# A change to a kernel

A Trainium2 kernel in raw Bass. Each change is traced through the code before it is run; then its result is given, and at the end why.

## The inputs

From the reference program:

~~~python
D_MODEL = 1024
BATCH = 1
SEQ = 512
DEPTH = 2
DEC_BATCH = 1
DEC_SEQ = 32
PAST_LEN = 1024
CHUNK = 64
Q_BLOCK = 128
MLA_HEADS = 8
MLA_D_NOPE = 64
MLA_D_ROPE = 32
MLA_D_V = 64
MLA_Q_RANK = 256
MLA_KV_RANK = 256
MLA_SCALE = (MLA_D_NOPE + MLA_D_ROPE) ** -0.5
ROPE_THETA = 10000.0
MASK_VALUE = -1e30
HG_HEADS = 4
HG_DK = 128
HG_DV = 128
LB_TINY = 1e-30
CM_CHUNK = 128
CM_GROUPS = 4
CM_WIDTH = 512
CM_GROUP_DIM = CM_WIDTH // CM_GROUPS
D_FF = -(-8 * D_MODEL // (3 * 256)) * 256
ALPHA = (2 * DEPTH) ** 0.25
BETA = (8 * DEPTH) ** -0.25
EPS = 1e-5
SPLIT_SIZES = (MLA_Q_RANK, MLA_KV_RANK, MLA_D_ROPE,
               HG_HEADS * HG_DK, HG_HEADS * HG_DK, HG_HEADS * HG_DV, HG_HEADS * HG_DV,
               CM_WIDTH, CM_WIDTH, D_MODEL, D_MODEL, D_MODEL)
D_IN = sum(SPLIT_SIZES)
kernel_name = "hybrid_mla_hgrn2_chunkmlp_stream_step"
~~~

The reference program's inputs, by name, type and shape:

~~~text
x_prompt: float32 [1, 512, 1024]
x_sample: float32 [1, 32, 1024]
cache_mla_ckv: float32 [2, 1, 1024, 256]
cache_mla_krope: float32 [2, 1, 1024, 32]
state_hgrn: float32 [2, 1, 4, 128, 128]
emb_ln_g: float32 [1024]
emb_ln_b: float32 [1024]
w_in: float32 [2, 1024, 6688]
q_norm_g: float32 [2, 256]
w_uq: float32 [2, 256, 768]
w_uk: float32 [2, 256, 8, 64]
kv_norm_g: float32 [2, 256]
w_uv: float32 [2, 256, 8, 64]
hg_lb: float32 [2, 512]
hg_norm_g: float32 [2, 4, 128]
cm_ln_g: float32 [2, 512]
cm_ln_b: float32 [2, 512]
cm_ws: float32 [2, 4, 128, 128]
cm_bs: float32 [2, 4, 128]
w_pa: float32 [2, 512, 1024]
w_pb: float32 [2, 512, 1024]
w_pc: float32 [2, 512, 1024]
w_o: float32 [2, 1024, 1024]
ln1_g: float32 [2, 1024]
ln1_b: float32 [2, 1024]
w_up: float32 [2, 1024, 5632]
w_down: float32 [2, 2816, 1024]
ln2_g: float32 [2, 1024]
ln2_b: float32 [2, 1024]
~~~

## The kernel

This version passes the check below. Parts that the changes do not touch are left out, as marked.

~~~python
from contextlib import ExitStack
import itertools
import numpy as np
import concourse.bass as bass
from concourse import mybir
F32 = mybir.dt.float32
F32R = mybir.dt.float32r
BF16 = mybir.dt.bfloat16
U8 = mybir.dt.uint8
ALU = mybir.AluOpType
ACT = mybir.ActivationFunctionType
AX = mybir.AxisListType
P = 128
DEPTH, D = 2, 1024
NP, NS = 512, 32
T = NP + NS
HALF = T // 2
PAST = 1024
KD = D // P
QR, KVR, ROPE, NOPE, HEADS, DV = 256, 256, 32, 64, 8, 64
# ... lines 21 to 30 left out
C_CKV, C_KR, C_HQ = QR, QR + KVR, QR + KVR + ROPE
C_HF, C_HI, C_HG, C_CU, C_CV, C_GATE = (C_HQ + 512 * i for i in range(1, 7))
RAW = 4
SLOT = 8 * P
U_CV, U_CU, U_HI, U_HF, U_HQ, U_HG, U_MC, U_CKV, U_CQ, U_KR = 0, 4, 8, 12, 16, 20, 24, 40, 42, 44
U_UV, U_MB, U_MA, U_WO, U_UP, U_DN, UNITS = 46, 48, 68, 84, 92, 136, 160
# ... lines 37 to 198 left out
def program(nc, A, OUT, ctx):
# ... lines 200 to 202 left out
    raw = [sb(f"raw{i}", [P, SLOT]) for i in range(RAW)]
    whi = [sb(f"whi{i}", [P, SLOT], F32R) for i in range(2)]
    wlo = [sb(f"wlo{i}", [P, SLOT], F32R) for i in range(2)]
# ... lines 206 to 210 left out
    tmp, gs = sb("tmp", [P, T]), sb("gs", [P, 2, T])
# ... lines 212 to 214 left out
    ones_d, ones_kv, ones_v = ones[:, 0, :], ones[:, 1, :], ones[:, 2, :]
# ... lines 216 to 233 left out
    ysum = at_off("ysum", 113152, [P, T])
# ... lines 235 to 239 left out
    Q, K, F = at_off("Q", 34816, [P, HH, T]), at_off("K", 43520, [P, HH, T]), at_off("F", 52224, [P, HH, T])
# ... lines 241 to 245 left out
    S = at_off("S", 101376, [P, 2, HH, P])
# ... lines 247 to 274 left out
    bank = [ring[:, 512 * i:512 * i + 512] for i in range(4)]
    PER = {
        "w_hi": UNITS, "w_lo": UNITS, "w_used": UNITS,
    }
# ... lines 279 to 295 stand in the diff
        "cv_stats": 5, "cv_var": 5, "cv_std": 1, "cv_rstd": 1, "cv_norm": 5, "cv_gain": 5, "cv_done": 5,
        "cm_wsTs0": 1, "cm_wsTs": 1, "cm_mixed": 5, "yc_hi": 1, "yc_lo": 1,
        "f_sig": 4, "f_done": 8,
        "og_sig": 4, "h_decay": 21, "h_f": 1,
# ... lines 300 to 311 left out
    def S_(name):
        if name not in sem:
            sem[name] = ctx.enter_context(nc.semaphore(name))
        return sem[name]
    def inc(name, times=1):
        used[name] = used.get(name, 0) + times
        return S_(name), (16 if name in DMA_SEMS else 1)
    def at(name, layer, k):
        assert k + BEFORE.get(name, 0) > 0 or isinstance(layer, int) and layer > 0, name
        return S_(name), layer * PER[name] + (k + BEFORE.get(name, 0))
    def x_split(layer, k):
        which, k = k // KD, k % KD
        mine = [j for j in range(KD) if (j in POOL_LO) == (k in POOL_LO)]
        return at("x_lo_pool" if k in POOL_LO else "x_lo_dve", layer, len(mine) * which + mine.index(k) + 1)
# ... lines 326 to 332 stand in the diff
    BEFORE.update({"x_hi": KD, "x_lo_pool": len(POOL_LO), "x_lo_dve": KD - len(POOL_LO)})
    PRIMED = {"vector": ("tile_free0", "tile_free1", "w_lo", "cv_var", "cv_norm", "h_lo"), "tensor": ("w_used",)}
    for names in PRIMED.values():
        for name in names:
# ... lines 337 to 339 left out
    def tile_view(t):
        return acc[t % 2][:, :].rearrange("p (b c) -> p b c", b=2)[:, :, 0:HALF]
    def flat_view(t):
        return acc[t % 2][:, 0:T].rearrange("p (b c) -> p b c", b=2)
    def wide_group(name):
# ... lines 345 to 351 stand in the diff
            return (wxh, wxl) if n % 2 else (whi[1], wlo[1])
        return whi[n % 2], wlo[n % 2]
    def prob(e, nk):
        return (pra, prb)[e // 2 % 2][:, e % 2, 0:nk]
    def prob_rows(e, nk):
        return (pta, ptb)[e // 2 % 2][:, e % 2, 0:nk]
    def two(ap):
        return ap.rearrange("p (b c) -> p b c", b=2)
    def tile_freed(name, layer, i=0, per=0):
        t = tile_at[name]
        return at(f"tile_free{t % 2}", layer, t // 2 + 1 + (per // 2) * i)
    def tile_free(name, times=1):
        return inc(f"tile_free{tile_at[name] % 2}", times)
    def group_ready(name, layer):
        return at("group_ready", layer, group_at[name] + 1)
    def group_freed(name, layer):
        g = group_at[name]
        return at(f"group_free{g % 4}", layer, g // 4 + 1)
    def group_free(name):
        return inc(f"group_free{group_at[name] % 4}")
    def gbank(name):
        return bank[group_at[name] % 4]
    def used_unit(layer, n):
        return at("w_used", layer, n + 1)
    def passed(eng, name):
        eng.sem_inc(S_(f"{name}_passed"), 1)
    def later_halves(ap, v):
        return ap.rearrange("p (b s m) -> p b s m", s=2, m=LEVELS[v - 1])[:, :, 1, :]
    w_in = A["w_in"].rearrange("l (k p) c -> l p k c", p=P)
    w_gate = A["w_in"][:, :, C_GATE:C_GATE + 3 * D].rearrange("l (k p) (g o c) -> l g o p k c", p=P, g=3, c=P)
# ... lines 382 to 387 left out
    def raw3(n, k, c, start=0):
        return raw[n % RAW][:, start:start + k * c].rearrange("p (k c) -> p k c", c=c)
# ... lines 390 to 392 left out
    def _(sp):
        def load(l, n, dst, src, i=0, per=0, first=True):
            if first:
                sp.wait_ge(*at("w_lo", l, max(n - RAW + 1, 0) + per * i))
                passed(sp, "sp")
            sp.dma_start(dst, src).then_inc(S_(f"load{n % RAW}"), 16)
        for c in (0, 2):
            sp.dma_start(xin[:, c, :], x_tiles[c]).then_inc(S_(f"xin{c}_load"), 16)
# ... lines 401 to 408 stand in the diff
            for n in range(4):
                load(l, U_HI + n, raw3(n, 2, 512), w_in[l, :, 2 * n:2 * n + 2, C_HI:C_HI + 512])
            def columns(first, col, many):
                for n in range(many):
                    load(l, first + n, raw3(first + n, KD, P), w_in[l, :, :, col + n * P:col + (n + 1) * P])
# ... lines 414 to 416 left out
            for c in range(8):
                load(l, U_MC + 2 * c, raw3(U_MC + 2 * c, KD, P), w_gate[l, 2, c])
                load(l, U_MC + 2 * c + 1, raw3(U_MC + 2 * c + 1, 4, P), w_pc[l, c])
            columns(U_CKV, C_CKV, 2)
            columns(U_CQ, 0, 2)
            for n in range(2):
                load(l, U_KR + n, raw3(U_KR + n, 4, ROPE), w_in[l, :, 4 * n:4 * n + 4, C_KR:C_KR + ROPE])
            for n in range(2):
                load(l, U_UV + n, raw[(U_UV + n) % RAW][:, 0:512], w_uv[l, n])
            for n in range(U_MB, U_MA):
                pair, c, part = unit_mb(n)
                if pair is not None:
                    load(l, n, raw3(n, 2, 2 * QD), w_uq[l, pair])
                    load(l, n, raw3(n, 2, P, 4 * QD), w_uk[l, pair], first=False)
                elif part == 0:
                    load(l, n, raw3(n, KD, P), w_gate[l, 1, c])
                else:
                    load(l, n, raw3(n, 4, P), w_pb[l, c])
            for n in range(U_MA, U_WO):
                c, part = unit_ma(n)
                if part == 0:
                    load(l, n, raw3(n, KD, P), w_gate[l, 0, c])
                else:
                    load(l, n, raw3(n, 4, P), w_pa[l, c])
            with sp.Fori(0, 2) as i:
                for j in range(4):
                    load(l, U_WO + j, raw3(U_WO + j, KD, P), w_o[l, 4 * i + j], i, 4)
            with sp.Fori(0, KF // 2) as i:
                for j in range(4):
                    load(l, U_UP + j, raw3(U_UP + j, KD, P), w_up[l, j % 2, 2 * i + j // 2], i, 4)
            for c in range(8):
# ... lines 448 to 454 stand in the diff
                sp.wait_ge(*at(f"group_free{g % 4}", DEPTH, g // 4 + 1))
                cols = slice(512 * h, 512 * h + 512)
                if c < 4:
                    sp.dma_start(OUT["y_p"][0, c * P:(c + 1) * P, cols], yout[:, c, cols]).then_inc(S_("y_out"), 16)
                else:
                    sp.dma_start(OUT["y_s"][0][:, cols], yout[96:128, 4, cols]).then_inc(S_("y_out"), 16)
        sp.wait_ge(S_("y_out"), 160)
    @block.tensor
    def _(pe):
        ngroup = [0]
        ntile = [0]
        def group(name, layer, pro=False):
            g = ngroup[0]
            ngroup[0] += 1
            group_at[name] = g
            if not (pro and g < 4):
                if pro:
                    pe.wait_ge(S_(f"group_free{g % 4}"), g // 4)
                else:
                    pe.wait_ge(*at(f"group_free{g % 4}", layer, g // 4))
            return bank[g % 4]
        def tile(name, layer, i=0, per=0):
            t = ntile[0]
            ntile[0] += 1
            tile_at[name] = t
            pe.wait_ge(*at(f"tile_free{t % 2}", layer, t // 2 + (per // 2) * i))
            return acc[t % 2]
        def unit_ready(layer, n, i=0, per=0):
            pe.wait_ge(*at("w_lo", layer, n + 1 + per * i))
        def wide(dst, n, ks, hi, lo, k0=0, start=True, stop=True, kw=P, off=0, col=0, ready=None, slot=None):
            w1, w2 = slot or (whi[n % 2], wlo[n % 2])
            last = None
            for a in range(ks):
# ... lines 488 to 490 left out
                for q, (w, x) in enumerate(((w1, hi), (w1, lo), (w2, hi))):
                    for b in range(2):
                        last = pe.matmul(dst[:, b * 512:b * 512 + HALF], w[:, c:c + P],
# ... lines 494 to 534 left out
        def vector_columns(layer):
            pe.wait_ge(*at("vec_load", layer, PER["vec_load"]))
# ... lines 537 to 539 left out
        def spatial_weights(layer):
            pe.wait_ge(*at("cm_load", layer, PER["cm_load"]))
# ... lines 542 to 558 left out
        def tree_level(layer, v):
            if v == 0:
                pe.wait_ge(*tile_freed("hq3", layer))
# ... lines 562 to 632 left out
        def row_rstd(dst, first):
            for c, t0 in enumerate(TOKENS):
                last = spread(dst, c * P, first + c, P if c < 4 else NS)
            return last
        def latent_rstd(layer, which):
            dst = tile(f"latr{which}", layer)
            pe.wait_ge(*at("lat_rstd", layer, which + 1))
            row_rstd(dst, L_RSTD + 5 * which).then_inc(*inc("lat_stat"))
# ... lines 641 to 681 left out
        def scores(layer, e):
# ... lines 683 to 685 left out
            if e % 8 == 0:
                pe.wait_ge(*tile_freed(f"k{h // 2}", layer))
# ... lines 688 to 745 left out
        def sample_values(layer, e):
            g = group(f"sol{e}", layer)
# ... lines 748 to 754 left out
        def sample_heads(layer, e):
            g = group(f"sa{e}", layer)
# ... lines 757 to 763 left out
        def early_mean(layer, which, name):
            pe.wait_ge(*tile_freed(name, layer))
            for b in range(2):
                g = group(f"early{which}{b}", layer)
                pe.matmul(g[:, 0:HALF], ones_v, y[:, 0, b * HALF:(b + 1) * HALF], start=True, stop=True).then_inc(*inc("group_ready"))
        def layer_norm(layer, which):
            sums, squares = group(f"sums{which}", layer), group(f"squares{which}", layer)
            pe.wait_ge(*at("sq_sum", layer, 6 * (which + 1)))
            for c, t0 in enumerate(TOKENS):
                pe.matmul(squares[:, c:c + 1], sq[:, 0, t0:t0 + P], ones_d[:, 0:1], start=c == 0, stop=False, skip_group_check=True)
            pe.wait_ge(*at("res_s", layer, 8 * (which + 1)))
            for c, t0 in enumerate(TOKENS):
                last = pe.matmul(sums[:, c:c + 1], ysum[:, t0:t0 + P], ones_d[:, 0:1], start=c == 0, stop=True, skip_group_check=True)
            last.then_inc(*inc("group_ready"))
            pe.wait_ge(*at("ln_sq", layer, KD * (which + 1)))
# ... lines 779 to 789 stand in the diff
            spread(rest, 0, 79, NS).then_inc(*inc("group_ready"))
        for name in PRIMED["tensor"]:
            pe.sem_inc(S_(name), 1)
        with pe.Fori(0, DEPTH) as l:
# ... lines 794 to 862 left out
            pe.sem_inc(*inc("group_ready"))
# ... lines 864 to 867 left out
            for step, *arg in merge_b_order("PE"):
# ... lines 869 to 873 left out
                elif step == "part":
                    n, k = arg
                    if k == 0:
# ... lines 877 to 879 left out
                        count, operand = (4, (ybh, ybl)) if part else (KD, (xh, xl))
# ... lines 881 to 895 left out
            for step, *arg in merge_a_order("PE"):
                if step == "part":
                    n, k = arg
                    if k == 0:
# ... lines 900 to 902 left out
                        count, operand = (4, (yah, yal)) if part else (KD, (xh, xl))
# ... lines 904 to 986 left out
    def _(act):
        def copy(dst, src):
            return act.activation(dst, src, ACT.Copy)
        def loaded(l, n, i=0, per=0):
            act.wait_ge(S_(f"load{n % RAW}"), l * PER[f"load{n % RAW}"] + (LOAD_AT[n] + 4 * per * i))
        def slot_free(l, n, i=0, per=0):
            act.wait_ge(*at("w_used", l, max(n - 1, 0) + per * i))
        def hi_part(l, n, i=0, per=0, times=1, width=SLOT):
            loaded(l, n, i, per)
            slot_free(l, n, i, per)
            copy(whi[n % 2][:, 0:width], raw[n % RAW][:, 0:width]).then_inc(*inc("w_hi", times))
        def hi_first_up(l, n):
            loaded(l, n)
            act.wait_ge(*at("w_used", l, {1: U_WO, 2: U_UP, 3: U_UP + 2}[n - U_UP]))
            copy(slot_of(n, 0)[0][:, :], raw[n % RAW][:, :]).then_inc(*inc("w_hi"))
        def hi_rope_key(l, n):
# ... lines 1003 to 1008 left out
            copy(w[:, :, 112:128], r[:, :, 0:16]).then_inc(*inc("w_hi"))
        def hi_pair(l, n, r_):
# ... lines 1011 to 1021 left out
            copy(whi[n % 2][:, 4 * P:6 * P], rk).then_inc(*inc("w_hi"))
        def next_hi(l, n):
            if n in (U_KR, U_KR + 1):
                hi_rope_key(l, n)
            elif U_MC <= n < U_CKV:
                hi_part(l, n, width=SLOT if (n - U_MC) % 2 == 0 else 4 * P)
            elif n in (U_UV, U_UV + 1):
                loaded(l, n)
                copy(uvr[:, n - U_UV, :], raw[n % RAW][:, 0:512]).then_inc(*inc("uv_copy"))
                hi_part(l, n, width=512)
            elif U_MB <= n < U_MA:
                pair, c, part = unit_mb(n)
                if pair is not None:
                    hi_pair(l, n, pair)
                else:
                    hi_part(l, n, width=SLOT if part == 0 else 4 * P)
            elif U_MA <= n < U_WO:
                hi_part(l, n, width=4 * P if unit_ma(n)[1] else SLOT)
            elif U_DN <= n < UNITS:
                hi_part(l, n, width=DOWN[(n - U_DN) % 3][1] * P)
            else:
                hi_part(l, n)
        def gate(l, name, n, k):
            act.wait_ge(*used_unit(l, n))
            if k >= 2:
                act.wait_ge(*tile_freed(f"p{name}{k - 2}", l))
            act.activation(two(gs[:, k % 2, :]), tile_view(tile_at[f"g{name}{k}"]), ACT.Sigmoid).then_inc(*tile_free(f"g{name}{k}"))
        def early_mean(l, which):
            for b in range(2):
                act.wait_ge(*group_ready(f"early{which}{b}", l))
                copy(tmp[:, b * HALF:(b + 1) * HALF], gbank(f"early{which}{b}")[:, 0:HALF]).then_inc(*group_free(f"early{which}{b}"))
        def square(l, which, k):
            act.wait_ge(*at("ln_centered", l, 7 * which + k + 1))
            if k > 2:
                act.wait_ge(*at("sq_sum", l, 6 * which + k - 2))
            act.activation(sq[:, 1 + (k - 1) % 2 if k else 0, :], y[:, k, :], ACT.Square).then_inc(*inc("ln_sq"))
        def layer_norm(l, which, name):
            act.activation(small[:, 80:81], eps, ACT.Sqrt)
            act.wait_ge(*tile_freed(name, l))
            act.activation(sq[:, 3, :], y[:, 7, :], ACT.Square).then_inc(*inc("ln_sq"))
            if which == 0:
# ... lines 1063 to 1068 stand in the diff
                bias = vcol[:, bcol + k:bcol + k + 1]
                if k in POOL_LO:
                    act.activation(y[:, k, :], y[:, k, :], ACT.Identity, bias=bias).then_inc(*inc("ln_biased"))
                    act.wait_ge(*at("ln_biased", l, len(POOL_LO) * which + POOL_LO.index(k) + 1))
# ... lines 1073 to 1092 left out
        for c in range(5):
            if c == 3:
                act.wait_ge(S_("load0"), 16)
                copy(whi[0][:, :], raw[0][:, :]).then_inc(S_("w_hi"), 1)
# ... lines 1097 to 1099 left out
                x_to_features(c - 1)
        act.wait_ge(S_("lb_shift"), DEPTH)
        act.activation(lbcol[:, 1, :, :], lbcol[:, 0, :, :], ACT.Exp).then_inc(S_("lb_exp"), 1)
        x_to_features(4)
# ... lines 1104 to 1111 stand in the diff
                    act.wait_ge(*group_ready(f"cv{c}", l))
                    act.activation(vcm[:, c, :], gbank(f"cv{c}")[:, :], ACT.Gelu).then_inc(*group_free(f"cv{c}"))
                else:
                    act.wait_ge(*used_unit(l, 3))
                    act.activation(vcm[:, c, :], acc[tile_at["cv4"] % 2][:, 0:512], ACT.Gelu).then_inc(*tile_free("cv4"))
            for k in range(4):
                next_hi(l, U_CU + k + 1)
                act.wait_ge(*used_unit(l, U_CU + k))
                act.activation(two(u[:, k, :]), tile_view(tile_at[f"cu{k}"]), ACT.Gelu).then_inc(*tile_free(f"cu{k}"))
# ... lines 1121 to 1123 left out
            for n in range(4):
                next_hi(l, U_HI + n + 1)
            for c in range(5):
# ... lines 1127 to 1129 left out
                else:
                    act.wait_ge(*used_unit(l, U_HI + 3))
                    copy(vhi[:, c, :], acc[tile_at["hi4"] % 2][:, 0:512]).then_inc(*tile_free("hi4"))
            for k in range(4):
                next_hi(l, U_HF + k + 1)
                act.wait_ge(*used_unit(l, U_HF + k))
                tv = tile_view(tile_at[f"hf{k}"])
                act.activation(two(F[:, k, :]), tv, ACT.Sigmoid).then_inc(*inc("f_sig"))
                act.activation(two(K[:, k, :]), tv, ACT.Sigmoid, scale=-1.0).then_inc(*tile_free(f"hf{k}"))
            for k in range(4):
                next_hi(l, U_HQ + k + 1)
                act.wait_ge(*used_unit(l, U_HQ + k))
                copy(two(Q[:, k, :]), tile_view(tile_at[f"hq{k}"])).then_inc(*tile_free(f"hq{k}"))
            for k in range(4):
                next_hi(l, U_HG + k + 1)
                act.wait_ge(*used_unit(l, U_HG + k))
                act.activation(two(og[:, k, :]), tile_view(tile_at[f"hg{k}"]), ACT.Sigmoid).then_inc(*inc("og_sig"))
# ... lines 1147 to 1164 left out
            def latent_out(n, t, name, k):
                act.wait_ge(*used_unit(l, n))
                copy(two(t[:, k, :]), tile_view(tile_at[f"{name}{k}"])).then_inc(*tile_free(f"{name}{k}"))
            def latent_squares(which, t, name):
                for k in range(2):
                    act.wait_ge(*tile_freed(f"{name}{k}", l))
# ... lines 1171 to 1173 left out
            def latent_std(which):
                act.wait_ge(*at("lat_stat", l, 2 * which + 1))
                act.activation(small[:, L_STD + 5 * which:L_STD + 5 * which + 5], acc[tile_at[f"latn{which}"] % 2][:, 0:5],
                               ACT.Sqrt, bias=eps).then_inc(*tile_free(f"latn{which}"))
# ... lines 1178 to 1250 left out
            for step, *arg in merge_b_order("ACT"):
                if step == "hi":
                    next_hi(l, arg[0])
                elif step == "q_out":
# ... lines 1255 to 1259 left out
                    copy(two(qp[0:NOPE, j, :]), tile_view(tile_at[f"q{2 * pair + j}"])[0:NOPE]).then_inc(*inc("q_nope"))
                elif step == "k_out":
# ... lines 1262 to 1265 left out
                    copy(two(kp[0:NOPE, 1, :]), kv_[NOPE:P]).then_inc(*tile_free(f"k{pair}"))
                elif step == "yb_hi":
                    act.wait_ge(*tile_freed("hr2", l))
                    for h in range(HH):
                        copy(ybh[:, h, :], o[:, h, :]).then_inc(*inc("yb_hi"))
                elif step == "tanh":
                    n, c = arg
                    act.wait_ge(*used_unit(l, n))
                    if c >= 2:
                        act.wait_ge(*tile_freed(f"pb{c - 2}", l))
                    act.activation(two(gs[:, c % 2, :]), tile_view(tile_at[f"gb{c}"]), ACT.Tanh, scale=0.5).then_inc(*tile_free(f"gb{c}"))
                elif step == "ukT_out":
                    pair, = arg
                    act.wait_ge(*group_ready(f"ukT{pair}", l))
                    for j in range(2):
                        ins = copy(ukT[0:NOPE, j, :], gbank(f"ukT{pair}")[64 * j:64 * j + 64, 0:KVR])
                    ins.then_inc(*group_free(f"ukT{pair}"))
                elif step == "ql_out":
                    pair, = arg
                    act.wait_ge(*group_ready(f"ql{pair}", l))
                    for j in range(2):
                        src = gbank(f"ql{pair}")[:, 0:4 * NS].rearrange("p (k j s) -> p k j s", k=2, j=2)[:, :, j, :]
                        h = 2 * pair + j
                        ins = copy(qlat[:, :, h * NS:(h + 1) * NS], src)
                    ins.then_inc(*group_free(f"ql{pair}"))
# ... lines 1291 to 1324 left out
            def sample_heads(e):
                act.wait_ge(*group_ready(f"sa{e}", l))
                src = gbank(f"sa{e}")[0:DV, 0:P].rearrange("p (r j s) -> p r j s", j=2, s=NS)
                for j in range(2):
                    ins = copy(att[64 * j:64 * j + 64, 2 * e:2 * e + 2, NP:T], src[:, :, j, :])
                ins.then_inc(*group_free(f"sa{e}"))
            for step, *arg in merge_a_order("ACT"):
                if step == "hi":
                    next_hi(l, arg[0])
                elif step == "tanh":
                    n, c = arg
                    act.wait_ge(*used_unit(l, n))
                    if c == 0:
                        act.wait_ge(*tile_freed("pb7", l))
                    act.activation(two(ga[:, c, :]), tile_view(tile_at[f"ga{c}"]), ACT.Tanh, scale=0.5).then_inc(*tile_free(f"ga{c}"))
# ... lines 1340 to 1384 left out
            def up_out(j, f, i, times):
                act.wait_ge(*at("w_used", l, U_UP + j + 1 + 4 * i))
                if j % 2 == 0:
                    act.activation(two(gs[:, 0, :]), tile_view(tile_at[f"up{j}"]), ACT.Sigmoid).then_inc(*inc("up_sig", times))
                else:
                    act.wait_ge(*tile_freed(f"up{j}", l, i, 4))
# ... lines 1391 to 1420 left out
    def _(dve):
        def tt(out, a, b, op):
            return dve.tensor_tensor(out, a, b, op)
        def f32(ap):
            return ap.bitcast(F32)
        def lo_part(l, n, i=0, per=0, times=1, width=SLOT):
            dve.wait_ge(*at("w_hi", l, n + 1 + per * i))
            tt(wlo[n % 2][:, 0:width], raw[n % RAW][:, 0:width], f32(whi[n % 2][:, 0:width]), ALU.subtract).then_inc(*inc("w_lo", times))
        def lo_first_up(l, n):
            dve.wait_ge(*at("w_hi", l, n + 1))
            hi, lo = slot_of(n, 0)
            tt(lo[:, :], raw[n % RAW][:, :], f32(hi[:, :]), ALU.subtract).then_inc(*inc("w_lo"))
        def negated_lo(out, src, hi):
            dve.scalar_tensor_tensor(out, src, -1.0, hi, ALU.mult, ALU.subtract)
        def next_lo(l, n):
            if n in (U_KR, U_KR + 1):
                dve.wait_ge(*at("w_hi", l, n + 1))
                r = raw3(n, 4, ROPE)
                w, h = (t[n % 2][:, 0:512].rearrange("p (k c) -> p k c", c=P) for t in (wlo, whi))
                tt(w[:, :, 64:96], r, f32(h[:, :, 64:96]), ALU.subtract)
                negated_lo(w[:, :, 96:112], r[:, :, 16:32], f32(h[:, :, 96:112]))
                tt(w[:, :, 112:128], r[:, :, 0:16], f32(h[:, :, 112:128]), ALU.subtract).then_inc(*inc("w_lo"))
            elif U_MC <= n < U_CKV:
                lo_part(l, n, width=SLOT if (n - U_MC) % 2 == 0 else 4 * P)
            elif n in (U_UV, U_UV + 1):
                lo_part(l, n, width=512)
            elif U_MB <= n < U_MA:
                pair, c, part = unit_mb(n)
                if pair is None:
                    lo_part(l, n, width=SLOT if part == 0 else 4 * P)
                else:
                    dve.wait_ge(*at("w_hi", l, n + 1))
                    r = raw[n % RAW][:, 0:4 * QD].rearrange("p (k c) -> p k c", c=QD)
                    w, h = (t[n % 2][:, 0:4 * P].rearrange("p (k c) -> p k c", c=P) for t in (wlo, whi))
                    tt(w[:, :, 0:QD], r, f32(h[:, :, 0:QD]), ALU.subtract)
                    negated_lo(w[:, :, QD:QD + 16], r[:, :, NOPE + 16:QD], f32(h[:, :, QD:QD + 16]))
                    tt(w[:, :, QD + 16:P], r[:, :, NOPE:NOPE + 16], f32(h[:, :, QD + 16:P]), ALU.subtract)
                    tt(wlo[n % 2][:, 4 * P:6 * P], raw[n % RAW][:, 4 * QD:4 * QD + 2 * P], f32(whi[n % 2][:, 4 * P:6 * P]),
                       ALU.subtract).then_inc(*inc("w_lo"))
            elif U_MA <= n < U_WO:
                lo_part(l, n, width=4 * P if unit_ma(n)[1] else SLOT)
            elif U_DN <= n < UNITS:
                lo_part(l, n, width=DOWN[(n - U_DN) % 3][1] * P)
            else:
                lo_part(l, n)
# ... lines 1466 to 1468 left out
        def residual(l, which, k, name, used):
# ... lines 1470 to 1472 left out
            if k == 7:
                dve.wait_ge(*at("res_s", l, 8 * which + 7))
                tt(two(ysum[:, :]), two(ysum[:, :]), tile_view(tile_at[name]), ALU.add).then_inc(*inc("res_s"))
            tt(two(y[:, k, :]), two(y[:, k, :]), tile_view(tile_at[name]), ALU.add).then_inc(*tile_free(name))
            if 0 < k < 7:
                dve.wait_ge(*tile_freed(name, l))
                early_center(l, which, k)
                dve.wait_ge(*at("ln_centered", l, 7 * which + k + 1))
                add_to_sum(l, which, k, k if k < 6 else 7)
        def add_to_sum(l, which, k, i):
            if i > 1:
                dve.wait_ge(*at("res_s", l, 8 * which + i - 1))
            tt(ysum[:, :], y[:, 0, :] if k == 1 else ysum[:, :], y[:, k, :], ALU.add).then_inc(*inc("res_s"))
        def early_center(l, which, k):
# ... lines 1487 to 1490 left out
                dve.wait_ge(*at("res_b", l, KD * which + 8))
            tt(y[:, k, :], y[:, k, :], tmp[:, :], ALU.subtract).then_inc(*inc("ln_centered" if k < 7 else "ln_ahead"))
            if k == 7:
                dve.wait_ge(*at("ln_ahead", l, which + 1))
# ... lines 1495 to 1501 stand in the diff
            tt(small[:, 81:86], small[:, 81:86], small[:, 81:86], ALU.mult).then_inc(*inc("ln_square"))
            dve.wait_ge(*group_ready(f"squares{which}", l))
            dve.wait_ge(*at("ln_square", l, which + 1))
            tt(small[:, 86:91], gbank(f"squares{which}")[:, 0:5], small[:, 81:86], ALU.subtract).then_inc(*group_free(f"squares{which}"))
            dve.wait_ge(*group_freed(f"squares{which}", l))
# ... lines 1507 to 1516 stand in the diff
                    ins = dve.scalar_tensor_tensor(two(y[:, k, :]), two(y[:, k, :]), vcol[:, gcol + k:gcol + k + 1], rstd, ALU.mult, ALU.mult)
                    ins.then_inc(*inc("ln_scaled"))
                if k < KD - 1:
                    center(k + 1)
                if k not in POOL_LO:
# ... lines 1522 to 1533 stand in the diff
        dve.memset(ones[:, 2, :], 1.0 / P)
        dve.memset(small[:, :], 0.0).then_inc(S_("set_a"), 1)
        for name in PRIMED["vector"]:
            dve.sem_inc(S_(name), 1)
# ... lines 1538 to 1549 left out
        def emb_normalise(c):
# ... lines 1551 to 1553 left out
            dve.tensor_scalar(xin[:, c, :], xin[:, c, :], small[:, 10 + 2 * c:11 + 2 * c], small[:, 45 + c:46 + c],
                              ALU.subtract, ALU.mult).then_inc(S_("emb_norm"), 1)
        dve.wait_ge(S_("set_a"), 2)
        for c in range(5):
# ... lines 1558 to 1560 left out
            if c == 1:
                dve.wait_ge(S_("pro_group"), 2)
                dve.tensor_copy(pcol[:, 0:16], bank[0][:, 0:16]).then_inc(S_("group_free0"), 1)
                dve.tensor_copy(lbcol[:, 0, :, :], bank[1][:, 16:24].rearrange("p (l h) -> p l h", l=DEPTH)).then_inc(S_("group_free1"), 1)
                dve.wait_ge(S_("group_free1"), 1)
                dve.tensor_reduce(lbcol[:, 2, 0, :], lbcol[:, 0, :, :].rearrange("p l h -> p h l"), AX.X, ALU.max).then_inc(S_("lb_max"), 1)
                dve.wait_ge(S_("lb_max"), 1)
                for k in range(DEPTH):
                    tt(lbcol[:, 0, k, :], lbcol[:, 0, k, :], lbcol[:, 2, 0, :], ALU.subtract).then_inc(S_("lb_shift"), 1)
        emb_normalise(4)
        dve.wait_ge(S_("group_free0"), 1)
        dve.wait_ge(S_("w_hi"), 1)
        tt(wlo[0][:, :], raw[0][:, :], f32(whi[0][:, :]), ALU.subtract).then_inc(S_("w_lo"), 1)
        for b in range(4):
            dve.wait_ge(S_(f"group_free{b}"), PRO_GROUPS // 4)
        for k in range(KD + 2):
            if k < KD:
                dve.tensor_scalar(y[:, k, :], y[:, k, :], pcol[:, k:k + 1], pcol[:, 8 + k:9 + k],
                                  ALU.mult, ALU.add).then_inc(S_("emb_ready"), 1)
            if k >= 2:
# ... lines 1581 to 1586 stand in the diff
        dve.reciprocal(lbcol[:, 2, 1, :], lbcol[:, 2, 0, :]).then_inc(S_("lb_max"), 1)
        dve.memset(lbcol[:, 0, 0, :], 0.0)
        dve.wait_ge(S_("lb_max"), 3)
        tt(lbcol[:, 0, 1, :], lbcol[:, 1, 1, :], lbcol[:, 2, 1, :], ALU.mult).then_inc(S_("lb_max"), 1)
        dve.wait_ge(S_("mask_load"), 32)
        dve.tensor_copy(levelmask[:, :, :], maskin[:, :, :])
        with dve.Fori(0, DEPTH) as l:
# ... lines 1594 to 1600 stand in the diff
                    dve.wait_ge(*group_freed(f"cv{c}", l))
                else:
                    dve.wait_ge(*tile_freed("cv4", l))
                dve.wait_ge(*at("cv_var", l, c))
# ... lines 1605 to 1609 left out
            def cv_normalise(c):
                dve.tensor_scalar(vcm[:, c, :], vcm[:, c, :], small[:, 10 + 2 * c:11 + 2 * c], small[:, 45 + c:46 + c],
                                  ALU.subtract, ALU.mult).then_inc(*inc("cv_norm"))
# ... lines 1613 to 1616 left out
            def mixed(c):
# ... lines 1618 to 1621 left out
                t3 = tmp[:, 0:4 * w].rearrange("p (k t) -> p k t", k=4)
# ... lines 1623 to 1627 left out
            def projections(first, many, after=None):
                for k in range(many):
                    next_lo(l, first + k + 1)
# ... lines 1631 to 1634 left out
            dve.wait_ge(*at("cm_load", l, PER["cm_load"]))
# ... lines 1636 to 1658 left out
            def after_hf(k):
                dve.wait_ge(*at("f_sig", l, k + 1))
                dve.tensor_scalar(F[:, k, :], F[:, k, :], lbl[:, 0, k:k + 1], lbl[:, 1, k:k + 1], ALU.mult, ALU.add).then_inc(*inc("f_done"))
                dve.wait_ge(*tile_freed(f"hf{k}", l))
# ... lines 1663 to 1665 left out
            dve.wait_ge(*tile_freed("cu3", l))
            projections(U_HQ, 4, mixed)
            def after_hg(k):
# ... lines 1669 to 1671 left out
                dve.scalar_tensor_tensor(two(og[:, k, :]), two(og[:, k, :]), vcol[:, V_HGG + k:V_HGG + k + 1],
                                         tile_view(tile_at[f"hg{k}"]), ALU.mult, ALU.mult).then_inc(*tile_free(f"hg{k}"))
                if k == 2:
                    dve.wait_ge(*at("yc_hi", l, 1))
                    tt(ycl[:, :, :], u[:, :, :], f32(ych[:, :, :]), ALU.subtract).then_inc(*inc("yc_lo"))
# ... lines 1677 to 1715 left out
            for c in range(8):
# ... lines 1717 to 1721 left out
                dve.wait_ge(*tile_freed(f"gc{c}", l))
                dve.wait_ge(*used_unit(l, U_MC + 2 * c + 1))
                tt(two(m[:, c, :]), two(gs[:, c % 2, :]), tile_view(tile_at[f"pc{c}"]), ALU.mult).then_inc(*tile_free(f"pc{c}"))
            def state_after(c):
# ... lines 1726 to 1736 left out
                for h in range(HH):
                    ins = dve.scalar_tensor_tensor(dst[:, h, :], src[:, h, :], F[:, h, f0:f0 + 1], g[:, h * P:(h + 1) * P], ALU.mult, ALU.add)
                ins.then_inc(*group_free(f"st{c}"))
            def latent_recip(which):
                dve.wait_ge(*tile_freed(f"latn{which}", l))
                dve.reciprocal(small[:, L_RSTD + 5 * which:L_RSTD + 5 * which + 5],
                               small[:, L_STD + 5 * which:L_STD + 5 * which + 5]).then_inc(*inc("lat_rstd"))
            def latent(which, t, gcol):
                dve.wait_ge(*at("lat_stat", l, 2 * which + 2))
                for k in range(2):
                    ins = dve.scalar_tensor_tensor(two(t[:, k, :]), two(t[:, k, :]), vcol[:, gcol + k:gcol + k + 1],
                                                   flat_view(tile_at[f"latr{which}"]), ALU.mult, ALU.mult)
                ins.then_inc(*tile_free(f"latr{which}"))
                dve.wait_ge(*tile_freed(f"latr{which}", l))
                dve.sem_inc(*inc("lat_done"))
            def latent_lo(which, lo, t, hi):
                dve.wait_ge(*at("lat_hi", l, which + 1))
                tt(lo[:, :, :], t[:, :, :], f32(hi[:, :, :]), ALU.subtract).then_inc(*inc("lat_lo"))
            def rope_key():
# ... lines 1756 to 1758 left out
                tt(two(tmp[64:96, :]), kv_[96:128], two(rot[96:128, :]), ALU.mult).then_inc(*tile_free("kr"))
                dve.wait_ge(*tile_freed("kr", l))
                tt(krT[64:96, :], krT[64:96, :], tmp[64:96, :], ALU.add).then_inc(*inc("kr_done"))
# ... lines 1762 to 1770 left out
            def hgrn_scale(i):
                dve.wait_ge(*at("h_stat", l, i + 1))
                for c in HR_CHUNKS[i]:
# ... lines 1774 to 1776 left out
                    ins = tt(tokens_of(o, c), tokens_of(o, c), r, ALU.mult)
                    ins.then_inc(*(tile_free(f"hr{i}") if c == HR_CHUNKS[i][-1] else inc("h_y")))
# ... lines 1779 to 1835 left out
            for step, *arg in merge_b_order("DVE"):
                if step == "lo":
                    next_lo(l, arg[0])
                elif step == "rope":
# ... lines 1840 to 1846 left out
                    tt(two(qp[64:96, j, :]), qv[64:96], two(rot[64:96, :]), ALU.mult).then_inc(*inc("q_rope"))
# ... lines 1848 to 1850 left out
                    tt(two(tmp[64:96, :]), qv[96:128], two(rot[96:128, :]), ALU.mult).then_inc(*tile_free(f"q{h}"))
                elif step == "turn":
                    pair, j = arg
                    h = 2 * pair + j
                    dve.wait_ge(*tile_freed(f"q{h}", l))
                    tt(qp[64:96, j, :], qp[64:96, j, :], tmp[64:96, :], ALU.add).then_inc(*inc("q_turned"))
# ... lines 1857 to 1863 left out
                elif step == "yb_lo":
                    for h in range(HH):
                        dve.wait_ge(*at("yb_hi", l, h + 1))
                        tt(ybl[:, h, :], o[:, h, :], f32(ybh[:, h, :]), ALU.subtract).then_inc(*inc("yb_lo"))
                elif step == "merge":
                    n, c = arg
                    dve.wait_ge(*tile_freed(f"gb{c}", l))
# ... lines 1871 to 1874 left out
                    dve.scalar_tensor_tensor(m[:, c, :], gs[:, c % 2, :], 0.5, m[:, c, :], ALU.mult, ALU.add).then_inc(*tile_free(f"pb{c}"))
# ... lines 1876 to 1897 left out
            def merged_lo(k):
                dve.wait_ge(*at("m_hi", l, k + 1))
                tt(ml[:, k, :], m[:, k, :], f32(mh[:, k, :]), ALU.subtract).then_inc(*inc("m_lo"))
            for step, *arg in merge_a_order("DVE"):
# ... lines 1902 to 1910 left out
                elif step == "ya_lo":
                    cols = slice(NP, T) if arg[0] else slice(0, NP)
                    dve.wait_ge(*at("ya_hi", l, arg[0] + 1))
                    tt(yal[:, :, cols], att[:, :, cols], f32(yah[:, :, cols]), ALU.subtract).then_inc(*inc("ya_lo"))
                elif step == "merge":
                    n, k = arg
                    dve.wait_ge(*tile_freed(f"ga{k}", l))
                    dve.wait_ge(*used_unit(l, n))
                    dve.scalar_tensor_tensor(two(ga[:, k, :]), two(ga[:, k, :]), 1.0, tile_view(tile_at[f"pa{k}"]),
                                             ALU.add, ALU.mult).then_inc(*tile_free(f"pa{k}"))
                    dve.wait_ge(*tile_freed(f"pa{k}", l))
# ... lines 1922 to 1939 left out
            def up_out(j, f, i, times):
                if j % 2 == 0:
                    dve.wait_ge(*at("up_sig", l, f + 1))
                    dve.wait_ge(*at("h_lo", l, f))
                    tt(two(gs[:, 1, :]), two(gs[:, 0, :]), tile_view(tile_at[f"up{j}"]), ALU.mult).then_inc(*tile_free(f"up{j}", times))
                else:
                    dve.wait_ge(*tile_freed(f"up{j - 1}", l, i, 4))
                    dve.wait_ge(*at("w_used", l, U_UP + j + 1 + 4 * i))
                    tt(two(gs[:, 1, :]), two(gs[:, 1, :]), tile_view(tile_at[f"up{j}"]), ALU.mult).then_inc(*tile_free(f"up{j}", times))
                    dve.wait_ge(*tile_freed(f"up{j}", l, i, 4))
                    dve.wait_ge(*at("h_hi", l, f + 1))
                    tt(hl[:, f, :], gs[:, 1, :], f32(hh[:, f, :]), ALU.subtract).then_inc(*inc("h_lo", times))
# ... lines 1952 to 1982 left out
    def _(pool):
# ... lines 1984 to 1987 left out
        def f32(ap):
            return ap.bitcast(F32)
        def layer_norm(l, which):
            for k in range(1, 7):
                pool.wait_ge(*at("ln_sq", l, KD * which + k + 1))
                passed(pool, "pool")
                if k > 1:
                    pool.wait_ge(*at("sq_sum", l, 6 * which + k - 1))
                    passed(pool, "pool")
                pool.tensor_tensor(sq[:, 0, :], sq[:, 1 + (k - 1) % 2, :], sq[:, 0, :], ALU.add).then_inc(*inc("sq_sum"))
# ... lines 1998 to 2073 left out
~~~

## The check

Each version is built for the chip and then run in the instruction-level simulator with its race detector on. The run must end, and the outputs must be finite and agree with the reference within bounds. A version can fail by a data race, a semaphore race, a deadlock, NaN or inf, wrong values, a read of memory that it has not written, or a refusal by the build. The simulator fills memory that was never written with NaN and refuses most reads of bytes that still belong to an earlier tile. The race detector takes semaphore waits and drains, with what follows from them, as order. Queue order serves between TensorE's matmuls and transposes, except in the row-tile case below; on another engine it does not order a compute instruction's write after an earlier compute instruction's read, whatever the distance. It also counts as data races, when nothing orders them, two engines on one PSUM bank and 32-partition quadrant, reads included; two matmuls from different row tiles of one tiling mode into one bank and quadrant; and two Pool instructions in which different Q7 cores both read or both write the same 16 partitions, the cores being counted from each operand's start partition. A wait on an engine's compute instruction covers its earlier compute instructions. Most reads of SBUF or PSUM bytes last written under another tensor's name are refused, padding included.

## Change 1, to the kernel above

~~~diff
--- before.py
+++ after.py
@@ -279,17 +279,17 @@
     BEFORE = {}
     LOAD_AT = []
     count = [0] * RAW
-    for n in range(UNITS + 1):
+    for n in range(UNITS + 2):
         two = U_MB <= n < U_MA and unit_mb(n)[0] is not None
         count[n % RAW] += 32 if two else 16
         LOAD_AT.append(count[n % RAW])
     for s in range(RAW):
-        PER[f"load{s}"] = count[s] - (16 if s == 0 else 0)
+        PER[f"load{s}"] = count[s] - (16 if s < 2 else 0)
     PER.update({
-        "tile_free0": 0, "tile_free1": 0, "group_ready": 216,
-        "group_free0": 54, "group_free1": 54, "group_free2": 54, "group_free3": 54,
+        "tile_free0": 0, "tile_free1": 0, "group_ready": 212,
+        "group_free0": 53, "group_free1": 53, "group_free2": 53, "group_free3": 53,
         "x_hi": 16, "x_lo_pool": 2 * len(POOL_LO), "x_lo_dve": 2 * (KD - len(POOL_LO)), "ln_biased": 2 * len(POOL_LO),
-        "ln_ahead": 2, "ln_centered": 14, "ln_exact": 16, "ln_square": 2, "ln_var": 2, "ln_std": 2, "ln_sq": 16, "sq_sum": 12,
+        "ln_ahead": 2, "ln_stat": 2, "ln_centered": 14, "ln_exact": 16, "ln_square": 2, "ln_var": 2, "ln_std": 2, "ln_sq": 16, "sq_sum": 12,
         "ln_rstd": 2, "ln_scaled": 16,
         "res_a": 16, "res_b": 16, "res_s": 16,
         "vec_load": 16 * 7, "cm_load": 16 * 4, "lb_done": 2,
@@ -326,7 +326,7 @@
     DMA_SEMS = {"mask_rows", "load0", "load1", "load2", "load3", "vec_load", "cm_load", "s_load", "s_out", "ktm_out",
                 "c_load", "v_out", "xin_load", "y_out", "const_load", "xv_load"}
     tile_at, group_at = {}, {}
-    TILES = 150
+    TILES = 152
     PER["tile_free0"], PER["tile_free1"] = (TILES + 1) // 2, TILES // 2
     GROUPS = PER["group_ready"]
     PRO_GROUPS = 12
@@ -345,7 +345,9 @@
         b = group_at[name] % 4
         return ring[:, 512 * b:512 * b + T].rearrange("p (b c) -> p b c", b=2)
     def mean_view(which):
-        b = group_at[f"mean{which}0"] % 4
+        if which:
+            return tile_view(tile_at["mean1"])
+        b = group_at["mean00"] % 4
         return ring[:, 512 * b:512 * b + 1024].rearrange("p (b c) -> p b c", b=2)[:, :, 0:HALF]
     def slot_of(n, i=1):
         if i == 0 and n > U_UP:
@@ -401,8 +403,9 @@
         sp.dma_start(xin[96:128, 4, :], A["x_sample"].rearrange("b t d -> (b t) d")).then_inc(S_("xin4_load"), 16)
         sp.wait_ge(S_("xin3_load"), 16)
         sp.dma_start(raw3(0, 2, 512), w_in[0, :, 0:2, C_CV:C_CV + 512]).then_inc(S_("load0"), 16)
+        sp.dma_start(raw3(1, 2, 512), w_in[0, :, 2:4, C_CV:C_CV + 512]).then_inc(S_("load1"), 16)
         with sp.Fori(0, DEPTH) as l:
-            for n in range(1, 4):
+            for n in range(2, 4):
                 load(l, U_CV + n, raw3(n, 2, 512), w_in[l, :, 2 * n:2 * n + 2, C_CV:C_CV + 512])
             for n in range(4):
                 load(l, U_CU + n, raw3(U_CU + n, KD, P), w_in[l, :, :, C_CU + n * P:C_CU + (n + 1) * P])
@@ -448,7 +451,8 @@
                 for j, (k0, kn) in enumerate(DOWN):
                     n = U_DN + 3 * c + j
                     load(l, n, raw3(n, kn, P), w_dn[l, c, :, k0:k0 + kn, :])
-            load(l, UNITS, raw3(0, 2, 512), w_in[1 - l, :, 0:2, C_CV:C_CV + 512])
+            for n in range(2):
+                load(l, UNITS + n, raw3(n, 2, 512), w_in[1 - l, :, 2 * n:2 * n + 2, C_CV:C_CV + 512])
         for h in range(2):
             for c in range(5):
                 g = 5 * h + c
@@ -779,11 +783,20 @@
             for c, t0 in enumerate(TOKENS):
                 last = pe.matmul(squares[:, c:c + 1], sq[:, 3, t0:t0 + P], ones_d[:, 0:1], start=False, stop=True, skip_group_check=True)
             last.then_inc(*inc("group_ready"))
+            if which:
+                dst = tile("mean1", layer)
+                for b in range(2):
+                    last = pe.matmul(dst[:, b * 512:b * 512 + HALF], ones_d, ysum[:, b * HALF:(b + 1) * HALF], start=True, stop=True)
+                last.then_inc(*inc("ln_stat"))
+                dst = tile("rstd1", layer)
+                pe.wait_ge(*at("ln_rstd", layer, 2))
+                row_rstd(dst, 75).then_inc(*inc("ln_stat"))
+                return
             for b in range(2):
-                g = group(f"mean{which}{b}", layer)
+                g = group(f"mean0{b}", layer)
                 pe.matmul(g[:, 0:HALF], ones_d, ysum[:, b * HALF:(b + 1) * HALF], start=True, stop=True).then_inc(*inc("group_ready"))
-            most, rest = group(f"rstd{which}", layer), group(f"rest{which}", layer)
-            pe.wait_ge(*at("ln_rstd", layer, which + 1))
+            most, rest = group("rstd0", layer), group("rest0", layer)
+            pe.wait_ge(*at("ln_rstd", layer, 1))
             for c in range(4):
                 last = spread(most, c * P, 75 + c, P)
             last.then_inc(*inc("group_ready"))
@@ -1063,6 +1076,10 @@
                 hi_first_up(l, U_UP + 2)
             act.wait_ge(*at("ln_var", l, which + 1))
             act.activation(small[:, 70:75], small[:, 86:91], ACT.Sqrt, bias=eps).then_inc(*inc("ln_std"))
+            if which:
+                next_hi(l, UNITS + 1)
+                act.wait_ge(*at("ln_exact", l, KD + 1))
+                copy(two(tmp[:, :]), mean_view(1)).then_inc(*tile_free("mean1"))
             bcol = V_L2B if which else V_L1B
             for k in range(KD):
                 act.wait_ge(*at("ln_scaled", l, KD * which + k + 1))
@@ -1104,8 +1121,10 @@
         for k in range(KD):
             act.wait_ge(S_("emb_ready"), k + 1)
             copy(xh[:, k, :], y[:, k, :]).then_inc(S_("x_hi"), 1)
+        act.wait_ge(S_("load1"), 16)
+        copy(whi[1][:, :], raw[1][:, :]).then_inc(S_("w_hi"), 1)
         with act.Fori(0, DEPTH) as l:
-            for n in range(4):
+            for n in range(1, 4):
                 next_hi(l, n + 1)
             for c in range(5):
                 if c < 4:
@@ -1495,7 +1514,9 @@
                 add_to_sum(l, which, 7, 6)
         def layer_norm(l, which, gcol, bcol):
             def center(k):
-                tt(two(y[:, k, :]), two(y[:, k, :]), mean_view(which), ALU.subtract).then_inc(*inc("ln_exact"))
+                if which and k == 1:
+                    dve.wait_ge(*tile_freed("mean1", l))
+                tt(two(y[:, k, :]), two(y[:, k, :]), two(tmp[:, :]) if which and k else mean_view(which), ALU.subtract).then_inc(*inc("ln_exact"))
             dve.wait_ge(*group_ready(f"sums{which}", l))
             dve.tensor_copy(small[:, 81:86], gbank(f"sums{which}")[:, 0:5]).then_inc(*group_free(f"sums{which}"))
             dve.wait_ge(*group_freed(f"sums{which}", l))
@@ -1507,10 +1528,10 @@
             dve.sem_inc(*inc("ln_var"))
             dve.wait_ge(*at("ln_std", l, which + 1))
             dve.reciprocal(small[:, 75:80], small[:, 70:75]).then_inc(*inc("ln_rstd"))
-            dve.wait_ge(*group_ready(f"mean{which}1", l))
+            dve.wait_ge(*(at("ln_stat", l, 1) if which else group_ready("mean01", l)))
             center(0)
-            dve.wait_ge(*group_ready(f"rest{which}", l))
-            rstd = wide_group(f"rstd{which}")
+            dve.wait_ge(*(at("ln_stat", l, 2) if which else group_ready("rest0", l)))
+            rstd = flat_view(tile_at["rstd1"]) if which else wide_group("rstd0")
             for k in range(KD):
                 if k < KD:
                     dve.wait_ge(*at("ln_exact", l, KD * which + k + 1))
@@ -1522,12 +1543,14 @@
                     dve.wait_ge(*at("x_hi", l, KD * which + k + 1))
                     dve.scalar_tensor_tensor(xl[:, k, :], y[:, k, :], vcol[:, bcol + k:bcol + k + 1], f32(xh[:, k, :]),
                                              ALU.add, ALU.subtract).then_inc(*inc("x_lo_dve"))
+                if which and k == 2:
+                    next_lo(l, UNITS + 1)
             dve.wait_ge(*at("ln_scaled", l, KD * (which + 1)))
-            dve.sem_inc(*group_free(f"mean{which}0"))
-            dve.sem_inc(*group_free(f"mean{which}1"))
-            dve.sem_inc(*group_free(f"rstd{which}"))
-            dve.sem_inc(*group_free(f"rest{which}"))
-            if which == 0:
+            if which:
+                dve.sem_inc(*tile_free("rstd1"))
+            else:
+                for name in ("mean00", "mean01", "rstd0", "rest0"):
+                    dve.sem_inc(*group_free(name))
                 lo_first_up(l, U_UP + 2)
         dve.memset(ones[:, 0, :], 1.0 / D)
         dve.memset(ones[:, 1, :], 1.0 / KVR)
@@ -1581,6 +1604,8 @@
                 dve.wait_ge(S_("x_hi"), k - 1)
                 tt(xl[:, k - 2, :], y[:, k - 2, :], f32(xh[:, k - 2, :]),
                    ALU.subtract).then_inc(S_("x_lo_pool" if k - 2 in POOL_LO else "x_lo_dve"), 1)
+        dve.wait_ge(S_("w_hi"), 2)
+        tt(wlo[1][:, :], raw[1][:, :], f32(whi[1][:, :]), ALU.subtract).then_inc(S_("w_lo"), 1)
         dve.wait_ge(S_("lb_exp"), 1)
         tt(lbcol[:, 2, 0, :], lbcol[:, 1, 0, :], lbcol[:, 1, 1, :], ALU.add).then_inc(S_("lb_max"), 1)
         dve.wait_ge(S_("lb_max"), 2)
@@ -1594,7 +1619,7 @@
             dve.wait_ge(S_("lb_max"), 4)
             dve.tensor_scalar(lbl[:, 0, :], lbcol[:, 0, l, :], -1.0, 1.0, ALU.mult, ALU.add).then_inc(*inc("lb_done"))
             dve.tensor_scalar(lbl[:, 1, :], lbcol[:, 0, l, :], LB_TINY, None, ALU.add).then_inc(*inc("lb_done"))
-            for n in range(4):
+            for n in range(1, 4):
                 next_lo(l, n + 1)
             def cv_stats(c):
                 if c < 4:
~~~

### Trace

1. Hunks in order.
   - `LOAD_AT` runs to unit 161. `PER["load1"]` is now `count[1] - 16`, group totals fall by 4 (53 per bank), and `ln_stat` is new at 2 per layer.
   - `TILES` goes 150 to 152.
   - `mean_view(1)` now reads tile `mean1` in `acc`.
   - SP loads unit 1 before the loop, starts the loop at unit 2, and ends a layer with units 160 and 161.
   - PE layer norm 1 uses tiles `mean1` and `rstd1` instead of four groups.
   - ACT in layer norm 1 does `next_hi(l, UNITS + 1)` and copies the mean to `tmp`. Its prologue splits unit 1, and its first loop starts at 1.
   - DVE centres k>0 of norm 1 from `tmp`, takes `rstd1`, runs `next_lo(l, UNITS + 1)` at k=2, frees the tile, and makes the lo of unit 1 in the prologue.

2. Load counts. Slot 1 holds units 1, 5, ..., 157, 161. Unit 1's 16 lands before the loop, so a layer adds `count[1] - 16`, which is the new `PER`. Unit 161 of layer 0 brings load1 to `LOAD_AT[161]`, and that equals `PER + LOAD_AT[1]`, unit 1's value for layer 1. Every later unit of layer 1 is offset by the same `PER`. The count agrees.

3. Can two DMAs on load1 be in flight together? `load` waits for `w_lo` at n-3 plus the primed 1. Unit 5 in layer 0 needs 3, which is prime plus units 0 and 1, so unit 1 was already read. Unit 161 needs 158 + 1, so units 0 to 157 are done and raw[1] is free. In layer 1, unit 2 needs 160 + 0 + 1 = 161, which covers units 0 to 159; raw[2]'s last user was 158. Unit 3 asks the same and raw[3]'s last user was 159. Unit 4 needs 162, so unit 160 in raw[0] is done. Unit 5 needs 163, so unit 161 is done. No two units' loads overlap on the load semaphores.

4. Split counts. Before the loop ACT posts `w_hi` 1 and 2; a layer then posts units 2 to 161, which is 160 and equals `UNITS`. `lo_part` of unit 161 waits for 162 + 160l, and the value after that copy is 2 + 160(l+1), the same number. `w_lo` runs alike with prime 1. The calls for unit 160 in the down loop are in lines left out, but that loop is untouched and the earlier balance already needed one.

5. Reuse of `whi[1]`, `wlo[1]`. `slot_free(l, 161)` waits for `w_used` at 160 + 1, meaning units 0 to 159 used; 159 was the last on slot 1. DVE's lo follows through `w_hi`. PE posts unit 159 before norm 1, so ACT does not block on something PE does later. In the loop ACT's unit 3 waits for `w_used` 2 + 1, so PE has used unit 1, and PE had waited for its lo.

6. Prologue. Who reads raw[1] there? SP fills it, ACT waits `load1` at 16 and copies, and DVE waits `w_hi` at 2 and subtracts. The old path waited only for primes. ACT reaches the copy after eight `x_hi`, each fed by `emb_ready` from DVE, which DVE posts before its wait for `w_hi` 2, so there is no circle. Any other prologue user of raw[1] or whi[1] would stand in lines left out.

7. Groups. The four removed were the last in the layer: indices 212 to 215 of 216, one per bank. `sums1` and `squares1` become 210 and 211. All other indices stand, 212 is a multiple of 4, so banks of the next layer and of the closing transposes start at bank 0 again. Four `group_ready` increments and one `group_free` per bank vanish; 212 and 53 match.

8. Tiles. 150 earlier tiles make `mean1` 150 in acc[0] and `rstd1` 151 in acc[1]. `mean1` waits for `tile_free0` at 76l + 75 + 1, prime plus 75 even tiles freed. `rstd1` waits the same on `tile_free1`, which includes the last down tile, whose `ysum` add precedes its freeing add on DVE. One free each: ACT on the mean copy, DVE's `sem_inc` after the last `ln_scaled`. 76 and 76 per layer. Tile 0 of layer 1 needs 77, hence the mean copy done.

9. Shapes. `row_rstd(dst, 75)` spreads columns 75 to 78 to 0..511 and column 79 to 512..543, NS wide, in the second bank. `flat_view` takes 0:544 as two halves of 272, as `latent` already does with the same layout. `tile_view(mean1)` takes 272 columns from each bank, where the matmuls wrote them. All columns read are written.

10. PSUM conflicts. PE writes acc[0] then posts `ln_stat` 1 on the second matmul. DVE waits 2l + 1 and does `center(0)`. ACT waits `ln_exact` at 16l + 9, which is that very instruction, then reads acc[0]. Meanwhile PE writes and DVE reads acc[1], other banks. DVE's read of `rstd1` waits `ln_stat` 2l + 2. No pair shares a bank unordered.

11. `tmp`. Earlier readers are DVE's `early_center`, queued before `center(0)`; ACT's wait on `ln_exact` covers them. `center(1)` waits `tile_freed("mean1")`, 76l + 77, met only after the copy since each other even tile was counted first. Later writers: DVE's own next write comes after it has waited each `ln_exact` (k=7 at the loop's top), so a write after those reads has a wait. ACT's next write, in `early_mean` of the next layer, waits for PE's `group_ready`, which follows DVE's add that frees `wo0`.

12. Cycle search. ACT sequence: `ln_std`, unit 161 hi, wait for `center(0)`, copy, then the scaled loop. DVE after `center(0)` needs `rstd1` from PE, which needs `ln_rstd`, posted already. Iteration k=0 scales, then `center(1)` needs ACT's copy, which needs only load 161 and `center(0)`. At k=2 DVE waits for hi of 161, which ACT did earlier. Load 161 needs lo of unit 157, done during the down product. No circle.

13. Operands. DVE `center` k>0 has two SBUF inputs both from partition 0; the scale has one PSUM input, which the Trainium skill's limit of one PSUM tensor input for VectorE permits. ACT reads PSUM and writes SBUF. `raw3(1, 2, 512)` is 1024 columns, the full slot the copy reads.

14. Weighing. No fault was found. The riskiest new access is ACT's overwrite of `tmp` with the mean, closed by `act.wait_ge(*at("ln_exact", l, KD + 1))` before it and `dve.wait_ge(*tile_freed("mean1", l))` after. Unprinted prologue uses of raw[1] remain the doubt. The forecast is that the version passes.

Verdict before the run: it passes the check (chance of passing: 87 in 100).

### Result

The version passed the check. It also gave the right result on a Trainium2 chip.

## Why change 1 passed

A near version failed with a data race:

~~~text
PsumBankConflict: PSUM bank conflict (core 0): Activation READ(acc0) and the earlier DVE READ(acc0) both use PSUM bank 0, partitions 0-31, and nothing orders them: the earlier instruction is DVE instruction #814 and engine Activation is only synchronized with DVE instructions through #812.
Prior Instruction I-13173 : DVE TensorTensor wait:S[ln_stat]>=R[DVE_tmp_11376] out=[dt.float32@y_49_set:[[4352, 128], [1, 544]]] in=[dt.float32@y_49_set:[[4352, 128], [1, 544]], dt.float32@acc0_set:[[1024, 128], [512, 2], [1, 272]]] op=AluOpType.subtract  update:S[ln_exact]++1
[cut]
~~~

From that version to this one (the hunks that bear on the fault; 7 others are left out):

~~~diff
--- before.py
+++ after.py
@@ -1076,6 +1078,7 @@
             act.activation(small[:, 70:75], small[:, 86:91], ACT.Sqrt, bias=eps).then_inc(*inc("ln_std"))
             if which:
-                act.wait_ge(*at("ln_stat", l, 1))
-                copy(two(tmp[:, :]), mean_view(1)).then_inc(*inc("ln_copy"))
+                next_hi(l, UNITS + 1)
+                act.wait_ge(*at("ln_exact", l, KD + 1))
+                copy(two(tmp[:, :]), mean_view(1)).then_inc(*tile_free("mean1"))
             bcol = V_L2B if which else V_L1B
             for k in range(KD):
@@ -1510,11 +1515,7 @@
         def layer_norm(l, which, gcol, bcol):
             def center(k):
-                copied = which and k > 2
-                ins = tt(two(y[:, k, :]), two(y[:, k, :]), two(tmp[:, :]) if copied else mean_view(which), ALU.subtract)
-                ins.then_inc(*inc("ln_exact"))
-                if which and k == 2:
-                    dve.wait_ge(*at("ln_exact", l, KD + 3))
-                    dve.wait_ge(*at("ln_copy", l, 1))
-                    dve.sem_inc(*tile_free("mean1"))
+                if which and k == 1:
+                    dve.wait_ge(*tile_freed("mean1", l))
+                tt(two(y[:, k, :]), two(y[:, k, :]), two(tmp[:, :]) if which and k else mean_view(which), ALU.subtract).then_inc(*inc("ln_exact"))
             dve.wait_ge(*group_ready(f"sums{which}", l))
             dve.tensor_copy(small[:, 81:86], gbank(f"sums{which}")[:, 0:5]).then_inc(*group_free(f"sums{which}"))
~~~

The likeliest place to break was ACT's new read of `acc0`, beside DVE's `center(0)`, which reads the same banks. `act.wait_ge(*at("ln_exact", l, KD + 1))` keeps them apart: the value is 16l + 9, which `center(0)` of norm 1 itself posts on completion.

The near version had `act.wait_ge(*at("ln_stat", l, 1))` there. That is the PE event DVE also waits on, so both engines could read at once. Its message names ACT's READ(acc0) against I-13173, a DVE subtract that waits on `ln_stat` and updates `ln_exact`. Among the centring subtracts only `center(0)` directly follows the `ln_stat` wait, so it is likely that one. That version's centres 1 and 2 read `acc0` as well.

The change also sends every k > 0 to `tmp`, after `dve.wait_ge(*tile_freed("mean1", l))`. This gives the order DVE read, ACT read, DVE reads of SBUF. The next user of `acc0`, tile 0 of the following layer, waits for `tile_free0` at 77, posted by ACT's copy.

The deciding rule is the Trainium skill's PSUM page: two engines on one bank and quadrant collide, ScalarE read against VectorE read included. The message applies the same rule. No chip run of the near version is shown.

The trace in hindsight. The forecast was right. Step 10 decided it, with "16l + 9, which is that very instruction"; step 11 closed `tmp` by the mean1 free at 76l + 77.

Step 6 is false in "The old path waited only for primes": the old unit 1 went through `hi_part`, whose `loaded` also waits on `load1`, and its `lo_part` waits on `w_hi`. The conclusion there is unaffected. Step 12 is also too narrow in "needs only load 161 and `center(0)`": `next_hi` of unit 161 stands before the copy in ACT's queue, and its `slot_free` also waits for `w_used` at 160l + 161, which step 5 had covered, so no circle follows.

Steps 7 and 8 rest partly on left-out lines: that the removed groups were 212 to 215, and that `mean1` is tile 150. The pass supports both. It also settles the doubt over unprinted prologue uses of `raw[1]`, for this run. The other recounted values hold: 159 for load 161, 161 for `slot_free`, 77 for tile 0.

To carry over. When a change lets a second engine read a PSUM bank and quadrant that another engine also reads, check that one read is ordered after the other's completion: waiting only on the same producer leaves the two reads unordered, and on trn2 two reads of one bank and quadrant collide.
